# A change to a kernel

A Trainium2 kernel in Tile for eight cores. Each change is traced through the code before it is run; then its result is given, and at the end why.

## The inputs

From the reference program:

~~~python
D_MODEL = 1024
BATCH = 1
SEQ = 1024
DEPTH = 1
ML_WIDTH = D_MODEL // 2
ML_HEADS = 4
ML_HEAD_DIM = ML_WIDTH // ML_HEADS
ML_CHUNK = 128
G_WIDTH = D_MODEL // 4
G_HEADS = 4
G_HEAD_DIM = G_WIDTH // G_HEADS
G_CHUNK = 128
C_WIDTH = D_MODEL // 4
C_GROUPS = 4
CONV_WIDTH = 31
MIX_WIDTH = ML_WIDTH + G_WIDTH + C_WIDTH
P_IN = 4 * ML_WIDTH + 2 * ML_HEADS + 2 * G_WIDTH + 2 * C_WIDTH
N_EXPERTS = 16
N_GROUPS = 4
EXPERTS_PER_GROUP = N_EXPERTS // N_GROUPS
TOP_K = 2
D_EXPERT = D_MODEL // 2
DEEPNORM_ALPHA = (2.0 * DEPTH) ** 0.25
DEEPNORM_BETA = (8.0 * DEPTH) ** -0.25
LN_EPS = 1e-5
kernel_name = "hybrid_mlstm_gmlp_conv_groupmoe_deepnorm"
~~~

The reference program's inputs, by name, type and shape, before any split over the cores:

~~~text
x: bfloat16 [1, 1024, 1024]
w_in: bfloat16 [1, 1024, 3080]
b_in: bfloat16 [1, 3080]
mlstm_norm_w: bfloat16 [1, 512]
gmlp_norm_w: bfloat16 [1, 256]
gmlp_norm_b: bfloat16 [1, 256]
gmlp_ws: bfloat16 [1, 4, 128, 128]
gmlp_bs: bfloat16 [1, 4, 128]
conv_w: bfloat16 [1, 31, 256]
conv_b: bfloat16 [1, 256]
conv_norm_w: bfloat16 [1, 256]
conv_norm_b: bfloat16 [1, 256]
w_out: bfloat16 [1, 1024, 1024]
ln1_w: bfloat16 [1, 1024]
ln1_b: bfloat16 [1, 1024]
router_w: bfloat16 [1024, 16]
router_b: bfloat16 [16]
w_gate: bfloat16 [1, 16, 1024, 512]
w_up: bfloat16 [1, 16, 1024, 512]
w_down: bfloat16 [1, 16, 512, 1024]
ln2_w: bfloat16 [1, 1024]
ln2_b: bfloat16 [1, 1024]
~~~

## The kernel

This version passes the check below. Parts that the changes do not touch are left out, as marked.

~~~python
from concourse import bass, mybir
BF = mybir.dt.bfloat16
F32 = mybir.dt.float32
U32 = mybir.dt.uint32
I32 = mybir.dt.int32
ALU = mybir.AluOpType
ACTF = mybir.ActivationFunctionType
AX = mybir.AxisListType
ALPHA = 2.0 ** 0.25
GROUPS = [list(range(8))]
BIG = 1.0e30
def input_shard_spec():
    half = (None, None, None, "hbm")
    return {"w_gate": half, "w_up": half, "w_down": (None, None, "hbm", None)}
def bc(ap, shape):
    return ap.to_broadcast(shape)
def kernel(tc, ins, outs):
    build(tc, ins, outs, None)
def build(tc, ins, outs, stage):
    nc = tc.nc
    gp = nc.gpsimd
    out = outs[0]
# ... lines 23 to 25 left out
    NOSYNC = mybir.DependencyInfo(mybir.DependencyClass.NoSync, mybir.DependencyReason.DATA)
    SYNC = mybir.DependencyInfo(mybir.DependencyClass.Sync, mybir.DependencyReason.DATA)
    from contextlib import ExitStack
    ctx = ExitStack()
    with ctx:
        cst = ctx.enter_context(tc.sbuf_pool(name="cst", bufs=1))
        wk = ctx.enter_context(tc.sbuf_pool(name="wk", bufs=1))
        ps = ctx.enter_context(tc.psum_pool(name="ps", bufs=8))
        def psum(shape, dt=F32, name="ps"):
            return ps.tile(shape, dt, name=name, tag="ps")
        def gate(dmas, after):
            for d in dmas:
                tc.add_manual_dep(d.ins, after.ins.name, SYNC, reason="load order")
        gmark = cst.tile([1, 8], F32, name="gmark")
        def mark_after_last(j):
            send = nc.cur_bb.bb.instructions[-1]
            m = gp.memset(gmark[:, j:j + 1], 0.0)
            tc.add_manual_dep(m.ins, send.name, NOSYNC, reason="after the send")
            return m
        wz = cst.tile([128, 512], BF, name="wz")
        nc.vector.memset(wz[:], 0.0)
        def warm(n):
            p = psum([128, 512])
            for _ in range(n):
                nc.tensor.matmul(p[:], lhsT=wz[:, 0:128], rhs=wz[:], start=True, stop=True)
        x = ins["x"][0]
        w_in = ins["w_in"][0].rearrange("(k p) c -> p k c", p=128)
        xo = wk.tile([128, 1024], BF, name="xo")
        xh = wk.tile([32, 1024], BF, name="xh", tag="XH")
        brow = cst.tile([1, 3080], BF, name="brow")
        cw_r = cst.tile([31, 256], BF, name="cw_r")
        wif = wk.tile([128, 8, 8], BF, name="wif")
        nc.scalar.dma_start(out=wif[:], in_=w_in[:, :, 2048:2056])
        nc.sync.dma_start(out=xo[:], in_=x[bass.ds(pid_sp * 128, 128), :])
        nc.scalar.dma_start(out=brow[:], in_=ins["b_in"][:, :])
        pv = nc.sync.snap((pid_sp * 128 + 992) % 1024)
        nc.sync.dma_start(out=xh[:], in_=x[bass.ds(pv, 32), :])
        nc.scalar.dma_start(out=cw_r[:], in_=ins["conv_w"][0])
        wk_ = wk.tile([128, 8, 512], BF, name="wk_", tag="A1")
        wv_ = wk.tile([128, 8, 512], BF, name="wv_", tag="A2")
        wqc = wk.tile([128, 2, 8, 512], BF, name="wqc", tag="B")
        wq_, wc_ = wqc[:, 0], wqc[:, 1]
        wgm = wk.tile([128, 8, 512], BF, name="wgm", tag="YB")
        wo_ = wk.tile([128, 8, 512], BF, name="wo_", tag="A1")
        w_out = wk.tile([128, 8, 1024], BF, name="w_out", tag="D")
        w_ov = ins["w_out"][0].rearrange("(k p) c -> p k c", p=128)
        def wload(t, c0, n=512):
            return nc.sync.dma_start(out=t, in_=w_in[:, :, c0:c0 + n])
        wload(wk_[:], 512)
        wload(wv_[:], 1024)
        ws_r = cst.tile([128, 4, 128], BF, name="ws_r")
        nc.sync.dma_start(out=ws_r[:], in_=ins["gmlp_ws"][0].rearrange("h t s -> t h s"))
        cb_row = cst.tile([1, 256], BF, name="cb_row")
        nc.sync.dma_start(out=cb_row[:], in_=ins["conv_b"][:, :])
        bs_r = cst.tile([4, 128], BF, name="bs_r")
        nc.sync.dma_start(out=bs_r[:], in_=ins["gmlp_bs"][0])
        rowv = wk.tile([1, 8192], BF, name="rowv", tag="WD")
        rows = {}
        off = 0
        for nm, key, n in (("gnw", "gmlp_norm_w", 256), ("gnb", "gmlp_norm_b", 256), ("cnw", "conv_norm_w", 256),
                           ("cnb", "conv_norm_b", 256), ("mnw", "mlstm_norm_w", 512), ("l1w", "ln1_w", 1024),
                           ("l1b", "ln1_b", 1024), ("l2w", "ln2_w", 1024), ("l2b", "ln2_b", 1024),
                           ("rb", "router_b", 16)):
            ap = ins[key][:].unsqueeze(0) if nm == "rb" else ins[key][:, :]
            nc.sync.dma_start(out=rowv[:, off:off + n], in_=ap)
            rows[nm] = (off, n)
            off += n
        wload(wq_, 0)
        wload(wgm[:], 2056)
        rw = cst.tile([128, 8, 16], BF, name="rw")
        late = [wload(wc_, 2568), wload(wo_[:], 1536)]
        late.append(nc.sync.dma_start(out=w_out[:, 4:8], in_=w_ov[:, 4:8]))
        late.append(nc.sync.dma_start(out=w_out[:, 0:4], in_=w_ov[:, 0:4]))
        late.append(nc.sync.dma_start(out=rw[:], in_=ins["router_w"].rearrange("(k p) e -> p k e", p=128)))
        lsp = nc.sync.snap(pid_sp // 2)
        wgu = wk.tile([128, 4, 8, 512], BF, name="wgu")
        wd = wk.tile([128, 4, 2, 1024], BF, name="wd", tag="WD")
        wgv = ins["w_gate"][0].rearrange("(g l) (k p) f -> g l p k f", l=4, p=128)
        wuv = ins["w_up"][0].rearrange("(g l) (k p) f -> g l p k f", l=4, p=128)
        wdv = ins["w_down"][0].rearrange("(g l) (k p) c -> g l p k c", l=4, p=128)
        onesb = cst.tile([1, 512], BF, name="onesb")
        nc.vector.memset(onesb[:], 1.0)
        one1 = cst.tile([1, 1], F32, name="one1")
        nc.vector.memset(one1[:], 1.0)
        warm(9)
        idf = cst.tile([128, 128], F32, name="idf")
        idb = cst.tile([128, 128], BF, name="idb")
        gp.memset(idf[:], 0.0)
        gp.affine_select(out=idf[:], in_=idf[:], compare_op=ALU.not_equal, fill=1.0, base=0,
                         pattern=[[-1, 128]], channel_multiplier=1)
        nc.vector.tensor_copy(idb[:], idf[:])
        onesf = cst.tile([128, 128], F32, name="onesf")
        nc.vector.memset(onesf[:], 1.0)
        triu = cst.tile([128, 128], F32, name="triu")
        gp.affine_select(out=triu[:], in_=onesf[:], compare_op=ALU.is_ge, fill=0.0, base=0,
                         pattern=[[1, 128]], channel_multiplier=-1)
        bigm = cst.tile([128, 128], F32, name="bigm")
        nc.vector.tensor_scalar(bigm[:], triu[:], -BIG, BIG, ALU.mult, ALU.add)
        nhalf = cst.tile([128, 4], F32, name="nhalf")
        nc.vector.memset(nhalf[:], -0.5)
        def rstd_of(var_ap, eps, n, name):
            t = wk.tile([128, n], F32, name=name)
            nc.vector.tensor_scalar(t[:], var_ap, eps, None, ALU.add)
            gp.tensor_tensor(t[:], t[:], nhalf[:, 0:n], ALU.pow)
            return t
        xT = wk.tile([128, 8, 160], BF, name="xT")
        for hf in range(2):
            pt = psum([128, 4, 160], BF)
            for j in range(4):
                k = hf * 4 + j
                nc.tensor.transpose(pt[:, j, 32:160], xo[:, k * 128:(k + 1) * 128], idb[:])
                nc.tensor.transpose(pt[:, j, 0:32], xh[:, k * 128:(k + 1) * 128], idb[0:32, 0:32])
            (nc.vector.tensor_copy if hf == 0 else nc.scalar.copy)(xT[:, hf * 4:hf * 4 + 4, :], pt[:])
        def proj_tok(wt, c0, n, b0):
            p = psum([128, n])
            nc.tensor.matmul(p[:], lhsT=onesb[:, 0:128], rhs=brow[:, b0:b0 + n], start=True, stop=False)
            for k in range(8):
                nc.tensor.matmul(p[:], lhsT=xT[:, k, 32:160], rhs=wt[:, k, c0:c0 + n],
                                 start=False, stop=(k == 7))
            return p
        nc.scalar.preload_act_table_set("natural_log_exp_and_others")
        p_if = proj_tok(wif, 0, 8, 2048)
        p_k = proj_tok(wk_, 0, 512, 512)
        ifs = wk.tile([128, 8], F32, name="ifs")
        nc.vector.tensor_copy(ifs[:], p_if[:])
        nab = wk.tile([128, 4], F32, name="nab")
        nc.vector.scalar_tensor_tensor(nab[:], ifs[:, 4:8], -1.0, ifs[:, 4:8], ALU.mult, ALU.min)
        ex = wk.tile([128, 4], F32, name="ex")
        nc.scalar.activation(ex[:], nab[:], ACTF.Exp)
        ln = wk.tile([128, 4], F32, name="ln")
        nc.scalar.activation(ln[:], ex[:], ACTF.Ln, bias=1.0)
        lf = wk.tile([128, 4], F32, name="lf")
        nc.vector.scalar_tensor_tensor(lf[:], ifs[:, 4:8], 0.0, ln[:], ALU.min, ALU.subtract)
        pb = psum([128, 8])
        nc.tensor.matmul(pb[:, 0:4], lhsT=triu[:], rhs=lf[:], start=True, stop=True)
        nc.tensor.matmul(pb[:, 4:8], lhsT=onesf[:], rhs=lf[:], start=True, stop=True)
        rcol = wk.tile([128, 4], F32, name="rcol")
        nc.vector.tensor_sub(rcol[:], ifs[:, 0:4], pb[:, 0:4])
        pR = psum([128, 4, 128])
        for h in range(4):
            nc.tensor.matmul(pR[:, h, :], lhsT=bc(rcol[:, h:h + 1], [128, 128]), rhs=idf[:], start=True, stop=True)
        bg = wk.tile([128, 8], F32, name="bg")
        nc.vector.tensor_copy(bg[:], pb[:])
        R = wk.tile([128, 4, 128], F32, name="R", tag="RR")
        nc.scalar.copy(R[:], pR[:])
        cm = wk.tile([128, 4, 128], F32, name="cm", tag="CM")
        for h in range(4):
            nc.vector.tensor_tensor_scan(cm[:, h, :], R[:, h, :], R[:, h, :], -3.0e38, ALU.max, ALU.max)
        wls = wk.tile([128, 4], F32, name="wls")
        nc.vector.tensor_sub(wls[:], rcol[:], cm[:, :, 127])
        wl = wk.tile([128, 4], F32, name="wl")
        nc.scalar.activation(wl[:], wls[:], ACTF.Exp)
        ksb = wk.tile([128, 512], BF, name="ksb")
        nc.scalar.mul(ksb[:], p_k[:], 128.0 ** -0.5)
        p_v = proj_tok(wv_, 0, 512, 1024)
        vx = wk.tile([128, 4, 130], BF, name="vx")
        nc.vector.memset(vx[:, :, 128:130], 1.0)
        p_v4 = p_v[:].rearrange("p (h d) -> p h d", h=4)
        wvx = wk.tile([128, 4, 130], BF, name="wvx")
        nc.vector.tensor_tensor(wvx[:, :, 0:128], p_v4, bc(wl[:].unsqueeze(2), [128, 4, 128]), ALU.mult)
        nc.vector.tensor_copy(wvx[:, :, 128:130], bc(wl[:].unsqueeze(2), [128, 4, 2]))
        nc.scalar.copy(vx[:, :, 0:128], p_v4)
        snd = wk.tile([128, 536], BF, name="snd")
        sndv = snd[:, 0:520].rearrange("p (h d) -> p h d", h=4)
        sc8 = snd[:, 520:536].bitcast(F32)
        nc.vector.tensor_add(sc8[:, 0:4], bg[:, 4:8], cm[:, :, 127])
        nc.vector.tensor_copy(sc8[:, 4:8], bg[:, 4:8])
        for hf in range(2):
            pc = psum([128, 2, 130])
            for j in range(2):
                h = hf * 2 + j
                nc.tensor.matmul(pc[:, j, :], lhsT=ksb[:, h * 128:(h + 1) * 128], rhs=wvx[:, h, :],
                                 start=True, stop=True)
            (nc.vector.tensor_copy if hf == 0 else nc.scalar.copy)(sndv[:, hf * 2:hf * 2 + 2, :], pc[:])
        st = wk.tile([128, 8, 536], BF, name="st", tag="YA")
        with tc.collective(replica_groups=GROUPS, shared_outs=[st[:]], sems=1) as cc:
            (rs,) = cc.sems
            inc = cc.remote_dma_broadcast_einops(st[:], snd[:], remote_sem=rs, repeat="R p f -> S p R f")
            mark = mark_after_last(0)
            cc.wait_inc(rs, inc, acquire=[st[:]])
        gate(late, mark)
        cwT = cst.tile([128, 2, 31], F32, name="cwT")
        pt = psum([128, 2, 32], BF)
        for g in range(2):
            nc.tensor.transpose(pt[:, g, 0:31], cw_r[:, g * 128:(g + 1) * 128], idb[0:31, 0:31])
        nc.scalar.mul(cwT[:], pt[:, :, 0:31], 0.5)
        diag = wk.tile([128, 2, 32, 128], BF, name="diag", tag="C")
        for g in range(2):
            for j0 in range(0, 31, 4):
                n = min(4, 31 - j0)
                gp.tensor_tensor(diag[:, g, j0:j0 + n], bc(idb[:].unsqueeze(1), [128, n, 128]),
                                 bc(cwT[:, g, j0:j0 + n].unsqueeze(2), [128, n, 128]), ALU.mult)
        mT = wk.tile([128, 4, 128], F32, name="mT", tag="MT")
        nc.vector.tensor_tensor(mT[:], cm[:], bc(bigm[:].unsqueeze(1), [128, 4, 128]), ALU.add)
        ET = wk.tile([128, 4, 128], F32, name="ET", tag="ET")
        for h in range(4):
            nc.scalar.activation(ET[:, h, :], mT[:, h, :], ACTF.Exp, bias=rcol[:, h:h + 1], scale=-1.0)
        prm = psum([128, 4])
        for h in range(4):
            nc.tensor.matmul(prm[:, h:h + 1], lhsT=cm[0:1, h, :], rhs=one1[:], start=True, stop=True)
        rmax = wk.tile([128, 4], F32, name="rmax")
        nc.vector.tensor_copy(rmax[:], prm[:])
        kT = wk.tile([128, 4, 128], BF, name="kT")
        pt = psum([128, 4, 128], BF)
        for h in range(4):
            nc.tensor.transpose(pt[:, h, :], ksb[:, h * 128:(h + 1) * 128], idb[:])
        nc.vector.tensor_copy(kT[:], pt[:])
        wsT = cst.tile([128, 4, 128], BF, name="wsT")
        bsT = cst.tile([128, 4], F32, name="bsT")
        pt = psum([128, 512], BF)
        for h in range(4):
            nc.tensor.transpose(pt[:, h * 128:(h + 1) * 128], ws_r[:, h, :], idb[:])
        nc.vector.tensor_tensor(wsT[:], pt[:].rearrange("p (h t) -> p h t", h=4),
                                bc(triu[:].unsqueeze(1), [128, 4, 128]), ALU.mult)
        pt = psum([128, 4], BF)
        nc.tensor.transpose(pt[:, 0:4], bs_r[:], idb[0:4, 0:4])
        nc.scalar.copy(bsT[:], pt[:])
        def spread(names, scale, tiles):
            o0 = rows[names[0]][0]
            n = sum(rows[a][1] for a in names)
            t = cst.tile([128, n], BF, name="v_" + names[0])
            for c in range(0, n, 512):
                m = min(512, n - c)
                p = psum([128, m])
                nc.tensor.matmul(p[:], lhsT=onesb[:, 0:128], rhs=rowv[:, o0 + c:o0 + c + m], start=True, stop=True)
                if scale != 1.0:
                    nc.scalar.mul(t[:, c:c + m], p[:], scale)
                else:
                    nc.scalar.copy(t[:, c:c + m], p[:])
            return t
        gn = spread(["gnw", "gnb"], 1.0, None)
        gnw, gnb = gn[:, 0:256], gn[:, 256:512]
        p_q = psum([128, 4, 128])
        for h in range(4):
            nc.tensor.matmul(p_q[:, h, :], lhsT=brow[:, h * 128:(h + 1) * 128], rhs=onesb[:, 0:128],
                             start=True, stop=False)
            for k in range(8):
                nc.tensor.matmul(p_q[:, h, :], lhsT=wq_[:, k, h * 128:(h + 1) * 128], rhs=xT[:, k, 32:160],
                                 start=False, stop=(k == 7))
        qT = wk.tile([128, 4, 128], BF, name="qT")
        nc.scalar.copy(qT[:], p_q[:])
        pS = psum([128, 4, 128])
        for h in range(4):
            nc.tensor.matmul(pS[:, h, :], lhsT=kT[:, h, :], rhs=qT[:, h, :], start=True, stop=True)
        PT = wk.tile([128, 4, 128], BF, name="PT")
        nc.vector.tensor_tensor(PT[:], pS[:], ET[:], ALU.mult)
        nloc = wk.tile([128, 4, 130], F32, name="nloc")
        for hf in range(2):
            pn = psum([128, 2, 130])
            for j in range(2):
                h = hf * 2 + j
                nc.tensor.matmul(pn[:, j, :], lhsT=PT[:, h, :], rhs=vx[:, h, :], start=True, stop=True)
            nc.scalar.copy(nloc[:, hf * 2:hf * 2 + 2, :], pn[:])
        cmk = cst.tile([128, 8, 8], F32, name="cmk")
        nc.vector.memset(cmk[:], 1.0)
        gp.affine_select(out=cmk[:], in_=cmk[:], compare_op=ALU.is_ge, fill=0.0, base=-1,
                         pattern=[[1, 8], [-1, 8]], channel_multiplier=0)
        maskr = cst.tile([128, 1, 8], F32, name="maskr")
        nc.vector.tensor_copy(maskr[:], cmk[:, bass.ds(pid_v, 1), :])
        pen = cst.tile([128, 1, 8], F32, name="pen")
        nc.vector.tensor_scalar(pen[:], maskr[:], BIG, -BIG, ALU.mult, ALU.add)
        rst = cst.tile([128, 32], F32, name="rst")
# ... lines 288 to 290 left out
        ug = wk.tile([128, 512], F32, name="ug", tag="XH")
        nc.scalar.activation(ug[:], p_g[:], ACTF.Gelu_apprx_tanh)
        ag = st[:, :, 520:536].bitcast(F32)
        am = wk.tile([128, 4, 8], F32, name="am")
        gm = wk.tile([128, 4, 8], F32, name="gm")
        mrb = bc(maskr[:], [128, 4, 8])
        nc.vector.tensor_tensor(gm[:], ag[:, :, 4:8].rearrange("p r h -> p h r"), mrb, ALU.mult)
        gsc = wk.tile([128, 32], F32, name="gsc")
# ... lines 299 to 305 left out
        M = wk.tile([128, 4], F32, name="M")
# ... lines 307 to 309 left out
        wt = wk.tile([128, 4, 8], F32, name="wt")
        nc.scalar.activation(wt[:], am[:], ACTF.Exp)
        mm = wk.tile([128, 4], F32, name="mm")
        nc.vector.tensor_tensor(mm[:], rmax[:], M[:], ALU.max)
        f12 = wk.tile([128, 3, 4], F32, name="f12")
# ... lines 315 to 318 left out
        sst = wk.tile([128, 8, 4, 130], BF, name="sst", tag="A2")
# ... lines 320 to 327 left out
        hc = wk.tile([128, 1024], BF, name="hc", tag="HC")
        bst = wk.tile([128, 6], F32, name="bst")
        nc.vector.bn_stats(bst[:], ug[:, 256:512])
        mv = wk.tile([128, 2], F32, name="mv")
        nc.vector.bn_aggr(mv[:], bst[:])
        rsg = rstd_of(mv[:, 1:2], 1e-5, 1, "rsg")
        z1 = wk.tile([128, 256], F32, name="z1", tag="RR")
        nc.vector.scalar_tensor_tensor(z1[:], ug[:, 256:512], mv[:, 0:1], gnw, ALU.subtract, ALU.mult)
        zb = wk.tile([128, 256], BF, name="zb")
# ... lines 337 to 345 left out
        cT = wk.tile([128, 2, 160], BF, name="cT")
        for g in range(2):
# ... lines 348 to 356 left out
            th = wk.tile([128, 160], F32, name="th%d" % g)
# ... lines 358 to 367 left out
        num = wk.tile([128, 4, 130], F32, name="num")
        nc.vector.tensor_tensor(nloc[:], nloc[:], bc(f12[:, 0, :].unsqueeze(2), [128, 4, 130]), ALU.mult)
        for hf in range(2):
            pn = psum([128, 2, 130])
            for j in range(2):
                h = hf * 2 + j
                for r in range(8):
                    nc.tensor.matmul(pn[:, j, :], lhsT=qT[:, h, :], rhs=sst[:, r, h, :], start=(r == 0), stop=(r == 7))
            for j in range(2):
                h = hf * 2 + j
                nc.vector.scalar_tensor_tensor(num[:, h, :], pn[:, j, :], f12[:, 1, h:h + 1], nloc[:, h, :],
                                               ALU.mult, ALU.add)
        bst2 = wk.tile([128, 6], F32, name="bst2")
        nc.vector.bn_stats(bst2[:], pcv[:])
        mv2 = wk.tile([128, 2], F32, name="mv2")
        nc.vector.bn_aggr(mv2[:], bst2[:])
        rsc = rstd_of(mv2[:, 1:2], 1e-5, 1, "rsc")
        c1 = wk.tile([128, 256], F32, name="c1", tag="MT")
        nc.vector.scalar_tensor_tensor(c1[:], pcv[:], mv2[:, 0:1], cnw, ALU.subtract, ALU.mult)
        nc.vector.scalar_tensor_tensor(c1[:], c1[:], rsc[:], cnb, ALU.mult, ALU.add)
        c2 = wk.tile([128, 256], F32, name="c2", tag="ET")
# ... lines 389 to 391 left out
        og = wk.tile([128, 512], F32, name="og")
        nc.scalar.activation(og[:], p_o[:], ACTF.Tanh, scale=0.5)
        nc.vector.scalar_tensor_tensor(og[:], og[:], 1.0, mnw, ALU.add, ALU.mult)
        den = wk.tile([128, 4], F32, name="den")
        nc.vector.scalar_tensor_tensor(den[:], num[:, :, 128], -1.0, num[:, :, 128], ALU.mult, ALU.max)
        nc.vector.tensor_tensor(den[:], den[:], f12[:, 2, :], ALU.max)
        rden = wk.tile([128, 4], F32, name="rden")
        nc.vector.reciprocal(rden[:], den[:])
        bs4 = wk.tile([128, 4, 6], F32, name="bs4")
        mv4 = wk.tile([128, 4, 2], F32, name="mv4")
        for h in range(4):
            nc.vector.bn_stats(bs4[:, h, :], num[:, h, 0:128])
        for h in range(4):
            nc.vector.bn_aggr(mv4[:, h, :], bs4[:, h, :])
        vs = wk.tile([128, 4], F32, name="vs")
        nc.vector.tensor_tensor(vs[:], mv4[:, :, 1], rden[:], ALU.mult)
        nc.vector.tensor_tensor(vs[:], vs[:], rden[:], ALU.mult)
        rs4 = rstd_of(vs[:], 1e-6, 4, "rs4")
        nc.vector.tensor_tensor(rs4[:], rs4[:], rden[:], ALU.mult)
        nb4 = wk.tile([128, 4], F32, name="nb4")
        nc.vector.scalar_tensor_tensor(nb4[:], mv4[:, :, 0], -1.0, rs4[:], ALU.mult, ALU.mult)
        ha = wk.tile([128, 4, 128], F32, name="ha", tag="CM")
        hT = wk.tile([128, 8, 128], BF, name="hT", tag="HT")
# ... lines 415 to 417 left out
        for h in (0, 1):
            nc.vector.tensor_scalar(ha[:, h, :], num[:, h, 0:128], mv4[:, h, 0:1], rs4[:, h:h + 1],
                                    ALU.subtract, ALU.mult)
        for hf in range(2):
            nc.vector.tensor_tensor(hc[:, hf * 256:(hf + 1) * 256],
                                    ha[:, hf * 2:hf * 2 + 2, :].rearrange("p h d -> p (h d)"),
                                    og[:, hf * 256:(hf + 1) * 256], ALU.mult)
        l1 = spread(["l1w", "l1b"], 1.0, None)
        l1w, l1b = l1[:, 0:1024], l1[:, 1024:2048]
        for hf in (1, 0):
            pt = psum([128, 4, 128], BF)
            for j in range(4):
                k = hf * 4 + j
                nc.tensor.transpose(pt[:, j, :], hc[:, k * 128:(k + 1) * 128], idb[:])
            (nc.vector.tensor_copy if hf == 0 else nc.scalar.copy)(hT[:, hf * 4:hf * 4 + 4, :], pt[:])
        x1 = wk.tile([128, 1024], F32, name="x1", tag="RT0")
        st1 = wk.tile([128, 2, 6], F32, name="st1")
        pys = [psum([128, 512]), psum([128, 512])]
        for (ks, first, last) in (((4, 5, 6, 7), True, False), ((0, 1, 2, 3), False, True)):
            for n in range(2):
                for i, k in enumerate(ks):
                    nc.tensor.matmul(pys[n][:], lhsT=hT[:, k, :], rhs=w_out[:, k, n * 512:(n + 1) * 512],
                                     start=(first and i == 0), stop=(last and i == 3))
        for n in range(2):
            nc.vector.scalar_tensor_tensor(x1[:, n * 512:(n + 1) * 512], xo[:, n * 512:(n + 1) * 512], ALPHA,
                                           pys[n][:], ALU.mult, ALU.add)
            nc.vector.bn_stats(st1[:, n, :], x1[:, n * 512:(n + 1) * 512])
        mv1 = wk.tile([128, 2], F32, name="mv1")
        nc.vector.bn_aggr(mv1[:], st1[:].rearrange("p a b -> p (a b)"))
        rs1 = rstd_of(mv1[:, 1:2], 1e-5, 1, "rs1")
        x1b = wk.tile([128, 1024], BF, name="x1b", tag="XB")
        for n in range(2):
            c = slice(n * 512, (n + 1) * 512)
            nc.vector.scalar_tensor_tensor(x1[:, c], x1[:, c], mv1[:, 0:1], l1w[:, c], ALU.subtract, ALU.mult)
        for n in range(2):
            c = slice(n * 512, (n + 1) * 512)
            nc.vector.scalar_tensor_tensor(x1b[:, c], x1[:, c], rs1[:], l1b[:, c], ALU.mult, ALU.add)
        if stage == "x1":
            store_debug(nc, out, x1b)
            return
        xall = tc.dram_tile([8, 128, 1024], BF, name="xall")
        with tc.collective(replica_groups=GROUPS, shared_outs=[xall], sems=1) as cc:
            (rs,) = cc.sems
# ... lines 461 to 469 left out
        gate(eloads[3:4], mark_x1)
        rb_t = spread(["rb"], 1.0, None)
        iota16 = cst.tile([128, 16], F32, name="iota16")
        def iota(shape, pattern, mult, base=0, dt=F32, name="io"):
            t = cst.tile(shape, dt, name=name)
            gp.iota(t[:], pattern=pattern, base=base, channel_multiplier=mult, allow_small_or_imprecise_dtypes=True)
            return t
        gp.iota(iota16[:], pattern=[[1, 16]], base=0, channel_multiplier=0, allow_small_or_imprecise_dtypes=True)
        io128 = iota([128, 128], [[1, 128]], 0, dt=BF, name="io128")
        io8 = iota([128, 8], [[1, 8]], 0, name="io8")
        io9 = iota([128, 9], [[128, 9]], 0, name="io9")
# ... lines 481 to 483 left out
        thx = cst.tile([128, 11, 3], F32, name="thx")
        gp.tensor_scalar(thx[:], thr[:], 1024.0, 0.5, ALU.is_ge, ALU.mult)
        gp.tensor_tensor(thr[:], thr[:], thx[:], ALU.add)
        W4 = cst.tile([128, 8, 4], F32, name="W4")
        gp.iota(W4[:, :, 0:1], pattern=[[0, 8], [0, 1]], base=0, channel_multiplier=1, allow_small_or_imprecise_dtypes=True)
        gp.iota(W4[:, :, 1:2], pattern=[[1, 8], [0, 1]], base=0, channel_multiplier=0, allow_small_or_imprecise_dtypes=True)
        ncum = cst.tile([128, 128], F32, name="ncum")
        gp.memset(ncum[:], 0.0)
        gp.affine_select(out=ncum[:], in_=ncum[:], compare_op=ALU.is_ge, fill=-1.0, base=-1,
                         pattern=[[1, 128]], channel_multiplier=-1)
        fold = cst.tile([128, 4, 64], BF, name="fold")
        gp.memset(fold[:], 0.0)
        for j in range(8):
            gp.tensor_tensor(fold[:, 0, 0:16], fold[:, 0, 0:16], idf[:, j * 16:(j + 1) * 16], ALU.add)
        for b in range(1, 4):
            gp.tensor_copy(fold[:, b, b * 16:(b + 1) * 16], fold[:, 0, 0:16])
        l2 = spread(["l2w", "l2b"], 1.0, None)
        l2w, l2b = l2[:, 0:1024], l2[:, 1024:2048]
        x1T = wk.tile([128, 8, 128], BF, name="x1T", tag="HT")
        for hf in range(2):
            pt = psum([128, 4, 128], BF)
            for j in range(4):
                k = hf * 4 + j
                nc.tensor.transpose(pt[:, j, :], x1b[:, k * 128:(k + 1) * 128], idb[:])
            (nc.vector.tensor_copy if hf == 0 else nc.scalar.copy)(x1T[:, hf * 4:hf * 4 + 4, :], pt[:])
        pl = psum([128, 16])
        for k in range(8):
            nc.tensor.matmul(pl[:], lhsT=x1T[:, k, :], rhs=rw[:, k, :], start=(k == 0), stop=(k == 7))
        sg = wk.tile([128, 16], F32, name="sg")
# ... lines 513 to 515 left out
        sel = wk.tile([128, 4, 4], F32, name="sel")
        nc.vector.tensor_tensor(sel[:].rearrange("p a b -> p (a b)"), sg[:], rb_t[:], ALU.add)
        selp = sel[:].rearrange("p g (a b) -> p g a b", b=2)
        g3 = wk.tile([128, 4, 3], F32, name="g3")
        hi = wk.tile([128, 4, 2], F32, name="hi")
# ... lines 521 to 523 left out
        gsco = wk.tile([128, 4], F32, name="gsco")
        nc.vector.reduce_max(gsco[:], g3[:], axis=AX.X)
        gmx = wk.tile([128, 1], F32, name="gmx")
        nc.vector.reduce_max(gmx[:], gsco[:], axis=AX.X)
        eq = wk.tile([128, 4], F32, name="eq")
        nc.vector.tensor_scalar(eq[:], gsco[:], gmx[:], None, ALU.is_equal)
        ceq = wk.tile([128, 4], F32, name="ceq")
        nc.vector.tensor_tensor_scan(ceq[:], eq[:], eq[:], 0.0, ALU.add, ALU.bypass)
        eqh = wk.tile([128, 4], F32, name="eqh")
        nc.vector.scalar_tensor_tensor(eqh[:], ceq[:], 1.0, eq[:], ALU.is_equal, ALU.mult)
        nc.vector.tensor_scalar(eq[:], eqh[:], BIG, -BIG, ALU.mult, ALU.add)
        nc.vector.tensor_tensor(sel[:], sel[:], bc(eq[:].unsqueeze(2), [128, 4, 4]), ALU.add)
        self_ = sel[:].rearrange("p a b -> p (a b)")
        mx8 = wk.tile([128, 8], F32, name="mx8")
        nc.vector.max(mx8[:], self_)
        ix8 = wk.tile([128, 8], U32, name="ix8")
        nc.vector.max_index(ix8[:], mx8[:], self_)
        ixf = wk.tile([128, 2], F32, name="ixf")
        nc.vector.tensor_copy(ixf[:], ix8[:, 0:2])
        oh = wk.tile([128, 16], F32, name="oh")
        nc.vector.tensor_scalar(oh[:], iota16[:], ixf[:, 0:1], None, ALU.is_equal)
        nc.vector.scalar_tensor_tensor(oh[:], iota16[:], ixf[:, 1:2], oh[:], ALU.is_equal, ALU.add)
        gtx = wk.tile([128, 20], F32, name="gtx")
        gt = gtx[:, 0:16]
        nc.vector.tensor_copy(gtx[:, 16:20], eqh[:])
        nc.vector.tensor_tensor(gt, oh[:], sg[:], ALU.mult)
        gsum = wk.tile([128, 1], F32, name="gsum")
        nc.vector.reduce_sum(gsum[:], gt, axis=AX.X)
        nc.vector.reciprocal(gsum[:], gsum[:])
        nc.vector.tensor_scalar(gt, gt, gsum[:], None, ALU.mult)
        gr = wk.tile([128, 8, 20], F32, name="gr")
        with tc.collective(replica_groups=GROUPS, shared_outs=[gr[:]], sems=1) as cc:
# ... lines 556 to 561 left out
        pc = psum([128, 2, 4, 8])
        nc.tensor.matmul(pc[:, 1], lhsT=onesf[:], rhs=ind, start=True, stop=True)
        nc.tensor.matmul(pc[:, 0], lhsT=ncum[:], rhs=ind, start=True, stop=True)
        S = wk.tile([128, 32], F32, name="S")
        tots = pc[:, 1].rearrange("p g r -> p (g r)")
        nc.vector.tensor_tensor_scan(S[:], tots, rst[:], 0.0, ALU.add, ALU.bypass)
        q1 = wk.tile([128, 4, 8], F32, name="q1")
# ... lines 569 to 571 left out
        pos = wk.tile([128, 8], F32, name="pos")
        nc.vector.reduce_sum(pos[:], q1[:].rearrange("p g r -> p r g"), axis=AX.X)
        Bv = S[:].rearrange("p (g r) -> p g r", r=8)[:, 0:3, 7]
        ge = wk.tile([128, 8, 9], F32, name="ge")
        nc.vector.tensor_tensor(ge[:], bc(pos[:].unsqueeze(2), [128, 8, 9]), bc(io9[:].unsqueeze(1), [128, 8, 9]),
                                ALU.is_ge)
        tq = wk.tile([128, 8], F32, name="tq")
        nc.vector.reduce_sum(tq[:], ge[:, :, 1:9], axis=AX.X)
        ub = wk.tile([128, 8], BF, name="ub")
        nc.vector.scalar_tensor_tensor(ub[:], tq[:], -128.0, pos[:], ALU.mult, ALU.add)
        OHlo = wk.tile([128, 8, 128], BF, name="OHlo", tag="MT")
        nc.vector.tensor_tensor(OHlo[:], bc(io128[:].unsqueeze(1), [128, 8, 128]),
                                bc(ub[:].unsqueeze(2), [128, 8, 128]), ALU.is_equal)
        gl = wk.tile([128, 8], F32, name="gl")
        grl = gr[:, :, 0:16].rearrange("p r (g l) -> p r g l", l=4)
        nc.vector.reduce_sum(gl[:], grl[:, :, :, bass.ds(lv, 1)].rearrange("p r g l -> p r (g l)"), axis=AX.X)
        nc.vector.tensor_scalar(gl[:], gl[:], 1.0 / ALPHA, None, ALU.mult)
        glb = wk.tile([128, 8], BF, name="glb")
        nc.vector.tensor_copy(glb[:], gl[:])
        nc.vector.tensor_copy(W4[:, :, 2], glb[:])
        nc.vector.tensor_sub(W4[:, :, 3], gl[:], W4[:, :, 2])
        OHhi = wk.tile([128, 8, 8], F32, name="OHhi")
        nc.vector.tensor_tensor(OHhi[:], ge[:, :, 0:8], ge[:, :, 1:9], ALU.subtract)
        V = wk.tile([128, 8, 4, 8], BF, name="V")
        nc.vector.tensor_tensor(V[:], bc(OHhi[:].unsqueeze(2), [128, 8, 4, 8]),
                                bc(W4[:].unsqueeze(3), [128, 8, 4, 8]), ALU.mult)
        pinv = psum([128, 4, 8])
        for r in range(8):
            nc.tensor.matmul(pinv[:], lhsT=OHlo[:, r, :], rhs=V[:, r], start=(r == 0), stop=(r == 7))
        invp = wk.tile([128, 8], F32, name="invp")
        nc.vector.tensor_copy(invp[:], pinv[:, 0])
        idx = wk.tile([128, 8], U32, name="idx")
        nc.vector.scalar_tensor_tensor(idx[:], pinv[:, 1], 128.0, invp[:], ALU.mult, ALU.add)
        xsh = [wk.tile([128, 4, 1024], BF, name="xs%d" % i, tag="A%d" % (i + 1)) for i in range(2)]
        xrows = xall.rearrange("r p f -> (r p) f")
        for t in range(8):
            gp.indirect_dma_start(out=xsh[t // 4][:, t % 4, :], out_offset=None, in_=xrows,
                                  in_offset=bass.IndirectOffsetOnAxis(ap=idx[:, t:t + 1], axis=0))
        gate(eloads[9:12], mark_after_last(3))
        nb = wk.tile([128, 11, 3], F32, name="nb")
        itf = wk.tile([128, 4, 12], F32, name="itf")
        nc.vector.memset(itf[:], 0.0)
        nc.vector.tensor_tensor(nb[:], thr[:], bc(Bv.unsqueeze(1), [128, 11, 3]), ALU.is_gt)
        til, grp = itf[:, 0, 0:11], itf[:, 1, 0:11]
        nc.vector.reduce_sum(grp, nb[:], axis=AX.X)
        nc.vector.tensor_sub(til, kio[:], grp)
        nc.vector.tensor_scalar(itf[:, 2, 0:11], til, 3.0, None, ALU.min)
        nc.vector.tensor_scalar(itf[:, 3, 0:11], til, -4.0, 0.0, ALU.add, ALU.max)
        iti = wk.tile([1, 4, 12], I32, name="iti")
        nc.vector.tensor_copy(iti[:], itf[0:1])
        fl = wk.tile([128, 2, 11], F32, name="fl")
        nc.vector.tensor_scalar(fl[:, 0], til, 3.5, None, ALU.is_lt)
        nc.vector.tensor_scalar(fl[:, 1], til, 3.5, None, ALU.is_gt)
        gs = wk.tile([128, 8], F32, name="gs")
        nc.vector.tensor_copy(gs[:], pinv[:, 2])
        nc.vector.tensor_tensor(gs[:], gs[:], pinv[:, 3], ALU.add)
        sg3 = wk.tile([128, 8, 3], F32, name="sg3")
        nc.vector.tensor_tensor(sg3[:], bc(sval[:].unsqueeze(2), [128, 8, 3]), bc(Bv.unsqueeze(1), [128, 8, 3]), ALU.is_ge)
        gid = wk.tile([128, 8], F32, name="gid")
        nc.vector.reduce_sum(gid[:], sg3[:], axis=AX.X)
        k1 = wk.tile([128, 11, 8], F32, name="k1")
        k2 = wk.tile([128, 11, 8], F32, name="k2")
        nc.vector.tensor_tensor(k1[:], bc(til.unsqueeze(2), [128, 11, 8]), bc(io8[:].unsqueeze(1), [128, 11, 8]), ALU.is_equal)
        nc.vector.tensor_tensor(k2[:], bc(grp.unsqueeze(2), [128, 11, 8]), bc(gid[:].unsqueeze(1), [128, 11, 8]), ALU.is_equal)
        nc.vector.tensor_tensor(k1[:], k1[:], k2[:], ALU.mult)
        nc.vector.tensor_tensor(k1[:], k1[:], bc(gs[:].unsqueeze(1), [128, 11, 8]), ALU.mult)
        gk = wk.tile([128, 11], F32, name="gk")
        nc.vector.reduce_sum(gk[:], k1[:], axis=AX.X)
        dsc = tc.dram_tile([128, 8], U32, name="dsc")
        nc.sync.dma_start(out=dsc, in_=idx[:])
        idx2 = wk.tile([128, 8], U32, name="idx2")
# ... lines 643 to 645 left out
        xsT = wk.tile([128, 8, 8, 128], BF, name="xsT", tag="D")
        yAB = [wk.tile([128, 4, 1024], BF, name="yA", tag="YA"), wk.tile([128, 4, 1024], BF, name="yB", tag="YB")]
        def load_tile(t):
            for hf in range(2):
                pt = psum([128, 4, 128], BF)
                for j in range(4):
                    k = hf * 4 + j
                    nc.tensor.transpose(pt[:, j, :], xsh[t // 4][:, t % 4, k * 128:(k + 1) * 128], idb[:])
                (nc.vector.tensor_copy if hf == 0 else nc.scalar.copy)(xsT[:, t, hf * 4:hf * 4 + 4, :], pt[:])
            nc.vector.tensor_scalar(yAB[t // 4][:, t % 4, :], xsh[t // 4][:, t % 4, :], 0.125, None, ALU.mult)
        def gate_up(i):
            th_, gh_ = min(i, 7) + 1, min(i, 3) + 1
            if i in (0, 10):
                tr, gr_ = (0, 0) if i == 0 else (7, 3)
                ltile = xsT[:, tr]
                lw = wgu[:, gr_]
                lwd = wd[:, gr_]
            else:
                tr = nc.tensor.value_load(iti[0:1, 0, i:i + 1], min_val=max(0, i - 3), max_val=th_ - 1)
                gr_ = nc.tensor.value_load(iti[0:1, 1, i:i + 1], min_val=0, max_val=gh_ - 1)
                ltile = xsT[:, 0:th_][:, bass.ds(tr, 1)].squeeze(1)
                lw = wgu[:, 0:gh_][:, bass.ds(gr_, 1)].squeeze(1)
                lwd = wd[:, 0:gh_][:, bass.ds(gr_, 1)].squeeze(1)
            p = psum([128, 512])
            for k in range(8):
                nc.tensor.matmul(p[:], lhsT=ltile[:, k, :], rhs=lw[:, k, :], start=(k == 0), stop=(k == 7))
            sl = wk.tile([128, 256], F32, name="sl", tag="SL%d" % (i % 2))
            nc.scalar.activation(sl[:], p[:, 0:256], ACTF.Silu)
            hd = wk.tile([128, 256], BF, name="hd", tag="HD%d" % (i % 2))
            nc.vector.scalar_tensor_tensor(hd[:], sl[:], gk[:, i:i + 1], p[:, 256:512], ALU.mult, ALU.mult)
            return hd, lwd
        def turn(i, hd, lwd):
            pt = psum([128, 2, 128], BF)
            for j in range(2):
                nc.tensor.transpose(pt[:, j, :], hd[:, j * 128:(j + 1) * 128], idb[:])
            hdT = wk.tile([128, 2, 128], BF, name="hdT", tag="HT%d" % (i % 2))
            nc.scalar.copy(hdT[:], pt[:])
            return hdT, lwd
        def down(i, hdT, lwd):
            pys = []
            for n in range(2):
                py = psum([128, 512])
                for j in range(2):
                    nc.tensor.matmul(py[:], lhsT=hdT[:, j, :],
                                     rhs=lwd[:, j, n * 512:(n + 1) * 512],
                                     start=(j == 0), stop=(j == 1))
                pys.append(py)
            for half in range(2):
                if (half == 0 and i > 6) or (half == 1 and i < 4):
                    continue
                yt = yAB[half]
                if i not in (0, 10):
                    dr = nc.vector.value_load(iti[0:1, 2 + half, i:i + 1], min_val=0, max_val=3)
                for n in range(2):
                    c = slice(n * 512, (n + 1) * 512)
                    dst = yt[:, 0 if i == 0 else 3, c] if i in (0, 10) else yt[:, bass.ds(dr, 1), c].squeeze(1)
                    if 4 <= i <= 6:
                        nc.vector.scalar_tensor_tensor(dst, pys[n][:], fl[:, half, i:i + 1], dst, ALU.mult, ALU.add)
                    else:
                        nc.vector.tensor_tensor(dst, pys[n][:], dst, ALU.add)
        orr = wk.tile([128, 8, 1024], BF, name="orr", tag="C")
        def finish_half(half):
            yr = wk.tile([128, 4, 1024], BF, name="yr%d" % half, tag="A1" if half else "B")
            with tc.collective(replica_groups=GROUPS, shared_outs=[yr[:]], sems=1) as cc:
                (rs,) = cc.sems
                inc = cc.remote_dma_broadcast_einops(yr[:], yAB[half][:], remote_sem=rs,
                                                     rearrange="R (S a) b c -> S (R a) b c")
                cc.wait_inc(rs, inc, acquire=[yr[:]])
            st2 = wk.tile([64, 2, 6], F32, name="st2%d" % half)
            pys = []
            for n in range(2):
                py = psum([64, 512])
# ... lines 718 to 722 left out
            mvz = wk.tile([64, 2], F32, name="mvz%d" % half)
            nc.vector.bn_aggr(mvz[:], st2[:].rearrange("p a b -> p (a b)"))
            rs2 = wk.tile([64, 1], F32, name="rs2%d" % half)
            nc.vector.tensor_scalar(rs2[:], mvz[:, 1:2], 1e-5 / (ALPHA * ALPHA), None, ALU.add)
            gp.tensor_tensor(rs2[:], rs2[:], nhalf[0:64, 0:1], ALU.pow)
            r2 = wk.tile([64, 1024], F32, name="r2%d" % half, tag="A2" if half else "RT0")
            ob = wk.tile([64, 1024], BF, name="ob%d" % half, tag="HC" if half else "XB")
# ... lines 730 to 761 left out
def store_debug(nc, out, t):
    nc.sync.dma_start(out=out[0, 0:128, :], in_=t[:])
~~~

## The check

Each version is built for the chip and then run in the instruction-level simulator with its race detector on. The run must end, and the outputs must be finite and agree with the reference within bounds. A version can fail by a data race, a semaphore race, a deadlock, NaN or inf, wrong values, a read of memory that it has not written, or a refusal by the build. The simulator fills memory that was never written with NaN and refuses most reads of bytes that still belong to an earlier tile. Tile gives a tile its slot at its first write; tiles of one tag take their slots in the order in which the code first writes them, while other ready work may be reordered; a deadlock over slots is found when the kernel is built.

## Change 1, to the kernel above

~~~diff
--- before.py
+++ after.py
@@ -79,6 +79,8 @@
         nc.sync.dma_start(out=cb_row[:], in_=ins["conv_b"][:, :])
         bs_r = cst.tile([4, 128], BF, name="bs_r")
         nc.sync.dma_start(out=bs_r[:], in_=ins["gmlp_bs"][0])
+        wload(wq_, 0)
+        wload(wgm[:], 2056)
         rowv = wk.tile([1, 8192], BF, name="rowv", tag="WD")
         rows = {}
         off = 0
@@ -90,8 +92,6 @@
             nc.sync.dma_start(out=rowv[:, off:off + n], in_=ap)
             rows[nm] = (off, n)
             off += n
-        wload(wq_, 0)
-        wload(wgm[:], 2056)
         rw = cst.tile([128, 8, 16], BF, name="rw")
         late = [wload(wc_, 2568), wload(wo_[:], 1536)]
         late.append(nc.sync.dma_start(out=w_out[:, 4:8], in_=w_ov[:, 4:8]))
@@ -145,7 +145,18 @@
             return p
         nc.scalar.preload_act_table_set("natural_log_exp_and_others")
         p_if = proj_tok(wif, 0, 8, 2048)
+        cwT = cst.tile([128, 2, 31], F32, name="cwT")
+        pt = psum([128, 2, 32], BF)
+        for g in range(2):
+            nc.tensor.transpose(pt[:, g, 0:31], cw_r[:, g * 128:(g + 1) * 128], idb[0:31, 0:31])
+        nc.scalar.mul(cwT[:], pt[:, :, 0:31], 0.5)
+        diag = wk.tile([128, 2, 32, 128], BF, name="diag", tag="C")
+        for j0 in range(0, 31, 4):
+            n = min(4, 31 - j0)
+            gp.tensor_tensor(diag[:, 0, j0:j0 + n], bc(idb[:].unsqueeze(1), [128, n, 128]),
+                             bc(cwT[:, 0, j0:j0 + n].unsqueeze(2), [128, n, 128]), ALU.mult)
         p_k = proj_tok(wk_, 0, 512, 512)
+        warm(4)
         ifs = wk.tile([128, 8], F32, name="ifs")
         nc.vector.tensor_copy(ifs[:], p_if[:])
         nab = wk.tile([128, 4], F32, name="nab")
@@ -204,17 +215,6 @@
             mark = mark_after_last(0)
             cc.wait_inc(rs, inc, acquire=[st[:]])
         gate(late, mark)
-        cwT = cst.tile([128, 2, 31], F32, name="cwT")
-        pt = psum([128, 2, 32], BF)
-        for g in range(2):
-            nc.tensor.transpose(pt[:, g, 0:31], cw_r[:, g * 128:(g + 1) * 128], idb[0:31, 0:31])
-        nc.scalar.mul(cwT[:], pt[:, :, 0:31], 0.5)
-        diag = wk.tile([128, 2, 32, 128], BF, name="diag", tag="C")
-        for g in range(2):
-            for j0 in range(0, 31, 4):
-                n = min(4, 31 - j0)
-                gp.tensor_tensor(diag[:, g, j0:j0 + n], bc(idb[:].unsqueeze(1), [128, n, 128]),
-                                 bc(cwT[:, g, j0:j0 + n].unsqueeze(2), [128, n, 128]), ALU.mult)
         mT = wk.tile([128, 4, 128], F32, name="mT", tag="MT")
         nc.vector.tensor_tensor(mT[:], cm[:], bc(bigm[:].unsqueeze(1), [128, 4, 128]), ALU.add)
         ET = wk.tile([128, 4, 128], F32, name="ET", tag="ET")
@@ -225,6 +225,8 @@
             nc.tensor.matmul(prm[:, h:h + 1], lhsT=cm[0:1, h, :], rhs=one1[:], start=True, stop=True)
         rmax = wk.tile([128, 4], F32, name="rmax")
         nc.vector.tensor_copy(rmax[:], prm[:])
+        for j in range(31):
+            nc.vector.tensor_scalar(diag[:, 1, j], idb[:], cwT[:, 1, j:j + 1], None, ALU.mult)
         kT = wk.tile([128, 4, 128], BF, name="kT")
         pt = psum([128, 4, 128], BF)
         for h in range(4):
@@ -429,26 +431,29 @@
             for j in range(4):
                 k = hf * 4 + j
                 nc.tensor.transpose(pt[:, j, :], hc[:, k * 128:(k + 1) * 128], idb[:])
-            (nc.vector.tensor_copy if hf == 0 else nc.scalar.copy)(hT[:, hf * 4:hf * 4 + 4, :], pt[:])
+            if hf == 0:
+                nc.vector.tensor_scalar(hT[:, 0:4, :], pt[:], 1.0 / ALPHA, None, ALU.mult)
+            else:
+                nc.scalar.mul(hT[:, 4:8, :], pt[:], 1.0 / ALPHA)
         x1 = wk.tile([128, 1024], F32, name="x1", tag="RT0")
         st1 = wk.tile([128, 2, 6], F32, name="st1")
         pys = [psum([128, 512]), psum([128, 512])]
-        for (ks, first, last) in (((4, 5, 6, 7), True, False), ((0, 1, 2, 3), False, True)):
+        for n in range(2):
+            nc.tensor.matmul(pys[n][:], lhsT=idb[:], rhs=xo[:, n * 512:(n + 1) * 512], start=True, stop=False)
+        for ks in ((4, 5, 6, 7), (0, 1, 2, 3)):
             for n in range(2):
-                for i, k in enumerate(ks):
+                for k in ks:
                     nc.tensor.matmul(pys[n][:], lhsT=hT[:, k, :], rhs=w_out[:, k, n * 512:(n + 1) * 512],
-                                     start=(first and i == 0), stop=(last and i == 3))
+                                     start=False, stop=(k == 3))
         for n in range(2):
-            nc.vector.scalar_tensor_tensor(x1[:, n * 512:(n + 1) * 512], xo[:, n * 512:(n + 1) * 512], ALPHA,
-                                           pys[n][:], ALU.mult, ALU.add)
-            nc.vector.bn_stats(st1[:, n, :], x1[:, n * 512:(n + 1) * 512])
+            nc.vector.bn_stats(st1[:, n, :], pys[n][:])
         mv1 = wk.tile([128, 2], F32, name="mv1")
         nc.vector.bn_aggr(mv1[:], st1[:].rearrange("p a b -> p (a b)"))
-        rs1 = rstd_of(mv1[:, 1:2], 1e-5, 1, "rs1")
+        rs1 = rstd_of(mv1[:, 1:2], 1e-5 / (ALPHA * ALPHA), 1, "rs1")
         x1b = wk.tile([128, 1024], BF, name="x1b", tag="XB")
         for n in range(2):
             c = slice(n * 512, (n + 1) * 512)
-            nc.vector.scalar_tensor_tensor(x1[:, c], x1[:, c], mv1[:, 0:1], l1w[:, c], ALU.subtract, ALU.mult)
+            nc.vector.scalar_tensor_tensor(x1[:, c], pys[n][:], mv1[:, 0:1], l1w[:, c], ALU.subtract, ALU.mult)
         for n in range(2):
             c = slice(n * 512, (n + 1) * 512)
             nc.vector.scalar_tensor_tensor(x1b[:, c], x1[:, c], rs1[:], l1b[:, c], ALU.mult, ALU.add)
@@ -580,8 +585,9 @@
         ub = wk.tile([128, 8], BF, name="ub")
         nc.vector.scalar_tensor_tensor(ub[:], tq[:], -128.0, pos[:], ALU.mult, ALU.add)
         OHlo = wk.tile([128, 8, 128], BF, name="OHlo", tag="MT")
-        nc.vector.tensor_tensor(OHlo[:], bc(io128[:].unsqueeze(1), [128, 8, 128]),
-                                bc(ub[:].unsqueeze(2), [128, 8, 128]), ALU.is_equal)
+        for (eng, a, b) in ((gp, 5, 8), (nc.vector, 0, 5)):
+            eng.tensor_tensor(OHlo[:, a:b], bc(io128[:].unsqueeze(1), [128, b - a, 128]),
+                              bc(ub[:, a:b].unsqueeze(2), [128, b - a, 128]), ALU.is_equal)
         gl = wk.tile([128, 8], F32, name="gl")
         grl = gr[:, :, 0:16].rearrange("p r (g l) -> p r g l", l=4)
         nc.vector.reduce_sum(gl[:], grl[:, :, :, bass.ds(lv, 1)].rearrange("p r g l -> p r (g l)"), axis=AX.X)
@@ -652,7 +658,13 @@
                     k = hf * 4 + j
                     nc.tensor.transpose(pt[:, j, :], xsh[t // 4][:, t % 4, k * 128:(k + 1) * 128], idb[:])
                 (nc.vector.tensor_copy if hf == 0 else nc.scalar.copy)(xsT[:, t, hf * 4:hf * 4 + 4, :], pt[:])
-            nc.vector.tensor_scalar(yAB[t // 4][:, t % 4, :], xsh[t // 4][:, t % 4, :], 0.125, None, ALU.mult)
+            ydst, ysrc = yAB[t // 4][:, t % 4, :], xsh[t // 4][:, t % 4, :]
+            if t < 2:
+                nc.vector.tensor_scalar(ydst, ysrc, 0.125, None, ALU.mult)
+            elif t < 4:
+                nc.scalar.mul(ydst, ysrc, 0.125)
+            else:
+                gp.tensor_scalar(ydst, ysrc, 0.125, None, ALU.mult)
         def gate_up(i):
             th_, gh_ = min(i, 7) + 1, min(i, 3) + 1
             if i in (0, 10):
~~~

### Trace

1. The hunks, in diff order:
   - (a) The `wq_` and `wgm` loads move above the ten `rowv` loads on the sync queue (tags B, YB, WD).
   - (b) `cwT`, its PSUM tile and `diag[:, 0]` (tag C) move between `p_if` and `p_k`. `warm(4)` follows `p_k`.
   - (c) The old `cwT`/`diag` block after `gate(late, mark)` goes away.
   - (d) `diag[:, 1]` becomes 31 VectorE `tensor_scalar` writes after `rmax`.
   - (e) `hT` is scaled by 1/ALPHA, an identity matmul adds `xo` into `pys`, and statistics and centring read PSUM. eps changes.
   - (f) `OHlo` is split: gpsimd takes 5:8 and vector takes 0:5.
   - (g) The 0.125 scaling in `load_tile` is shared among vector (t 0-1), scalar (t 2-3) and gpsimd (t 4-7).

2. Hunk (a). Can a moved load wait on something behind it? `wqc` is the first printed B tile, `wgm` the first YB tile and `rowv` the first WD tile, so none waits for a predecessor. `late` still comes last. Its `wo_` load needs tag A1 back from `wk_`, whose only printed reader is `p_k`, and it needs `mark`. Everything the send requires (`wk_`, `wv_`, `wif`, `brow`, `xo`, `xh`) is issued before it. `rowv` is also issued before `late`, so `spread` does not depend on a gated load. No cycle appears.

3. Hunk (b), names and data. `cw_r` comes from `nc.scalar.dma_start(out=cw_r[:], ...)`, ungated. `idb` is written by `nc.vector.tensor_copy(idb[:], idf[:])` before `xT`. The transposes write columns 0:31 of each 32-column row. For bf16 transposes the Trainium skill's PSUM page says elements go in pairs and an odd last one is paired with zero. Row 0 covers bytes 0-61 and its pad falls on 62-63. Row 1 starts at byte 64, on a word boundary. The pad hits column 31, which `pt[:, :, 0:31]` never reads.

4. Hunk (b), loops. `j0` runs 0, 4, ..., 28 with n = 4 except for the last, where n = 3. Writes to `diag[:, 0]` cover 0:31. For j0=28 the broadcasts are [128,3,128] on both sides. All operands are in SBUF, so gpsimd may touch them; the PSUM read of `pt` stays on scalar.

5. PSUM slots with eight buffers. First writes run: warm(9), two `xT` tiles, `p_if`, the `cwT` tile, `p_k`, warm(4), `pb`. That makes eight. `pR` is the ninth and needs a free slot. The warm(9) tile has no reader and finishes with its own matmuls, and the `xT` tiles are drained by copies ahead. `p_v` is the tenth, then two `pc` tiles. `p_k` stays live until `ksb`, whose scalar multiply waits only on `p_k` and on scalar work before it. That work needs `pR` and `pb`, which already have slots, so nothing blocks `ksb`. The slot question has a terminating chain.

6. Does the moved gpsimd work stall the send? The seven 4-wide products and the 3-wide one precede the send on the gpsimd queue and need only `cwT` and `idb`. PE reaches those transposes before `p_k`, and the scalar multiply precedes `ex`. None needs the collective. `mark_after_last(0)` takes the last traced instruction immediately after the broadcast call, and no line was inserted between them. The mark still names the same kind of send.

7. Hunks (c) and (d). The removed block held no wait or increment. The two halves of `diag` now cover index 0 by gpsimd and index 1 by vector. For j=0, 15, 30 the write is `diag[:, 1, j]`, shape [128,128], with `idb` as input and `cwT[:, 1, j:j+1]` as a [128,1] fp32 pointer scalar. Index 31 is unwritten in both versions, and the printed range is 31 taps. The conv loop that reads `diag` is left out. `orr` takes tag C afterwards in both orders. All inputs start at partition 0, so the quadrant hang of the Trainium skill's VectorE page has no instance here.

8. Hunk (e), algebra. The identity matmul gives `xo`, and the other eight add (h/ALPHA)·W. So PSUM holds (ALPHA·xo + hW)/ALPHA. Its variance is that of the old value over ALPHA², and eps is `1e-5 / (ALPHA * ALPHA)`, so rstd is ALPHA times the old one. Centred value times rstd therefore equals the old result. `x1` is then multiplied by `rs1` into `x1b`, and no other printed line needs the unscaled `x1`; lines 461 to 469 are left out.

9. Hunk (e), accumulation. `start=True` occurs once per bank, on the identity matmul. K order is 4,5,6,7 for n=0, then n=1, then 0..3. `stop=(k == 3)` lands on the ninth matmul of each bank. Each [128,512] fp32 output fills 2048 bytes, one bank, so the second start cannot clear bits of the first. bf16 `idb` and bf16 `xo` match in dtype, and products with 1.0 are exact in fp32. The rounding of `hT` after scaling is a bf16 rounding as before, of relative size unchanged.

10. Hunk (e), access. `bn_stats` on vector reads 512 fp32 in PSUM. The centring op has one PSUM tensor, `pys[n]`, plus SBUF `l1w` and a pointer scalar, within the limit of one PSUM tensor input. `x1` is now first written at the centring, still ahead of its readers, and every byte of both halves is written. `pys` lives longer, but no PSUM tile is requested between its creation and that read.

11. Hunk (f). Slices are 5:8 (3 rows) and 0:5 (5 rows), together all 8. The writes are disjoint and come from two engines. `ub` is wholly written by vector before both. MT previously held `c1`; Tile orders the gpsimd first write after its release. bf16 comparison outputs are 0 or 1, and lane values to 127 are exact in bf16. Is `is_equal` accepted on gpsimd `tensor_tensor`? The Trainium skill does not say. The kernel does run `ALU.is_ge` in `gp.tensor_scalar` and `pow` in `gp.tensor_tensor` there, which lowers but does not erase that risk.

12. Hunk (g). t=0,1 vector, t=2,3 scalar, t=4..7 gpsimd, all SBUF bf16, and 0.125 is an exact power of two. `yA` now has vector and scalar writers, and `down` modifies it through `bass.ds(dr, 1)` on vector. Could a late scalar write overwrite an accumulation? Traced order ties each init before the `down` that may reach its index, provided `load_tile` calls stay where they were; those calls are left out and unchanged. Tile tracks the cross-engine write-after-write on `yt`. For half 1 at i=4, `dr` is 0 when `til` is at most 4, so `yB[:, 0]` needs t=4, a gpsimd write that the vector read must wait for. The send in `finish_half` reads all of `yAB[half]` and receives the same dependencies. `finish_half` is partly left out.

13. No tile is added in SBUF and no shape grows. The riskiest new access is gpsimd writing `OHlo[:, 5:8]` and `yB` beside VectorE. Tile's tracking closes the first between `ub` and the `pinv` matmuls, and the second before `down` adds through `dst`. Remaining doubt lies in the builder's acceptance of gpsimd `is_equal` and in the unprinted schedule. The forecast is a pass.

Verdict before the run: it passes the check (chance of passing: 85 in 100).

### Result

The version was refused by the build.

~~~text
AssertionError: tensor_tensor on nc.gpsimd: is_equal with in0 dt.bfloat16, in1 dt.bfloat16 and out dt.bfloat16 has no Pool-engine datapath: with a floating-point out the Pool engine runs only pow, or add, subtract and mult on floating-point inputs (neuron-cc: NCC_IBIR766 "the Pool engine only supports pow/add/subtract/mult for float TensorTensor", or NCC_IXCG966 / NCC_IXCG083 when in0 is a 32- or 64-bit integer); use nc.vector.tensor_tensor
~~~

## Trying a fix

Step 11 raised this doubt without settling it. The message refuses gpsimd `tensor_tensor` with `is_equal` when `in0`, `in1` and out are bfloat16. These are `io128`, `ub` and `OHlo`, and change 1's loop hands rows 5:8 to `gp`. With a floating-point out, Pool runs only pow, or add, subtract and mult on floating-point inputs. The `ALU.is_ge` that step 11 cites is in `gp.tensor_scalar`, another instruction, so it shows nothing here. The other printed gpsimd `tensor_tensor` calls use mult, add or pow. The repair can run this comparison for all eight rows on an engine that has it. VectorE already compares rows 0:5 in the same form, so one call over 0:8 needs neither a new opcode nor an intermediate result. Only the split is undone.

~~~diff
--- before.py
+++ after.py
@@ -586,7 +586,6 @@
         nc.vector.scalar_tensor_tensor(ub[:], tq[:], -128.0, pos[:], ALU.mult, ALU.add)
         OHlo = wk.tile([128, 8, 128], BF, name="OHlo", tag="MT")
-        for (eng, a, b) in ((gp, 5, 8), (nc.vector, 0, 5)):
-            eng.tensor_tensor(OHlo[:, a:b], bc(io128[:].unsqueeze(1), [128, b - a, 128]),
-                              bc(ub[:, a:b].unsqueeze(2), [128, b - a, 128]), ALU.is_equal)
+        nc.vector.tensor_tensor(OHlo[:], bc(io128[:].unsqueeze(1), [128, 8, 128]),
+                                bc(ub[:].unsqueeze(2), [128, 8, 128]), ALU.is_equal)
         gl = wk.tile([128, 8], F32, name="gl")
         grl = gr[:, :, 0:16].rearrange("p r (g l) -> p r g l", l=4)
~~~

The refused gpsimd comparison is gone, and VectorE writes all 8 rows of `OHlo` before the `pinv` matmuls read them, as in the passing kernel. No tile or byte of space is added. The build stopped here, so later code of change 1 is untested: the bf16 `gp.tensor_scalar` multiply for tiles 4 to 7, and the slot schedule, could still fail. The multiply is plain arithmetic and the traced dependencies look closed, so a pass is likely. Chance of passing: 88 in 100.

The patched version passed the check.

The pass confirms that the comparison on Pool was what the build refused and that no further fault shows in the check; it was not run on a chip. The patch cures the fault and adds no order beyond the data's. It gives up the gpsimd share of `OHlo`; the other hunks stay, though no run tested any of them alone. No other printed line needs mending.

## Why change 1 failed

The rule comes from the message: with a floating-point output, Pool runs `tensor_tensor` only with pow, or with add, subtract and mult on floating-point inputs. Before the change the same comparison ran as one `nc.vector.tensor_tensor` over all eight rows, so the choice of engine protected it.

On a chip. The build refuses this version, so no program exists and nothing reaches a chip.

The trace in hindsight. Step 11 went wrong. It reached the exact question, "Is `is_equal` accepted on gpsimd `tensor_tensor`?", and then took comfort from `ALU.is_ge` in `gp.tensor_scalar` and `pow` in `gp.tensor_tensor`. The first is a different instruction and the second a different operation. The printed `tensor_tensor` comparisons before the change all stand on `nc.vector`, which was a warning but no proof.

Step 13 named "the builder's acceptance of gpsimd `is_equal`" as a doubt and still forecast a pass, ranking ordering as the riskiest access.

Step 5 counts correctly: `pb` takes the eighth slot, `pR` is the ninth tile and `p_v` the tenth. It names the two `pc` tiles after them without testing their slots. The patched version keeps this order and passed.

Step 9 is wrong to call the rounding of `hT` "a bf16 rounding as before". Before the change `hT` was a plain copy of a bf16 transpose of the bf16 `hc`, which rounds nothing; the scaling by 1/ALPHA adds a second bf16 rounding. The patched version keeps that scaling and passed within the bounds, so the refusal does not turn on it.

To carry over. When a `tensor_tensor` moves from VectorE to gpsimd, check its operation together with its input and output dtypes: with a floating-point output, Pool takes only pow, or add, subtract and mult on floating-point inputs. A comparison accepted there in `tensor_scalar` is no evidence for `tensor_tensor`.
